# A change to a kernel

A Trainium2 kernel in Tile. Each change is traced through the code before it is run; then its result is given, and at the end why.

## The inputs

From the reference program:

~~~python
D_MODEL = 1024
BATCH = 1
SEQ = 256
DEPTH = 2
N_Q_HEADS = 16
N_KV_HEADS = 4
HEAD_DIM = 64
GROUP = N_Q_HEADS // N_KV_HEADS
WINDOW = 128
BLOCK = 128
ATTN_W = N_Q_HEADS * HEAD_DIM
KV_W = N_KV_HEADS * HEAD_DIM
CONV_W = D_MODEL
CONV_K = 3
REC_W = D_MODEL
REC_HEADS = 4
REC_HEAD_DIM = REC_W // REC_HEADS
REC_CONV_K = 4
LRU_C = 8.0
N_BRANCH = 3
BRANCH_W = D_MODEL
SPLIT_SIZES = (ATTN_W, KV_W, KV_W, CONV_W, CONV_W, CONV_W, REC_W, REC_W, N_BRANCH * D_MODEL)
IN_COLS = ATTN_W + 2 * KV_W + 3 * CONV_W + 2 * REC_W + N_BRANCH * D_MODEL
N_KEYS = 128
N_EXPERTS = N_KEYS * N_KEYS
PEER_HEADS = 8
PEER_TOPK = 16
PEER_KEY_DIM = 256
PEER_HALF = PEER_KEY_DIM // 2
PEER_CHUNK = 128
PLE_DIM = 256
EPS = 1e-6
NEG_INF = -1e30
kernel_name = "hybrid_swa_conv_rglru_peer"
_drawn_inputs = setup_inputs
def setup_inputs(seed: int = 0) -> dict:
    key = jax.random.key(seed)
    ks = jax.random.split(key, 26)
    f32 = jnp.float32
    def nrm(k, shape, scale):
        return jax.random.normal(k, shape, f32) * scale
    a0 = jax.random.uniform(ks[12], (DEPTH, REC_W), f32, 0.9, 0.999) ** (1.0 / LRU_C)
    return {
        "x": nrm(ks[0], (BATCH, SEQ, D_MODEL), 1.0),
        "p": nrm(ks[1], (DEPTH, BATCH, SEQ, PLE_DIM), 1.0),
        "norm_mix": 1.0 + nrm(ks[2], (DEPTH, D_MODEL), 0.02),
        "w_in": nrm(ks[3], (DEPTH, D_MODEL, IN_COLS), D_MODEL ** -0.5),
        "attn_sinks": nrm(ks[4], (DEPTH, N_Q_HEADS), 0.5),
        "conv_w": nrm(ks[5], (DEPTH, CONV_K, CONV_W), CONV_K ** -0.5),
        "rec_conv_w": nrm(ks[6], (DEPTH, REC_CONV_K, REC_W), REC_CONV_K ** -0.5),
        "rec_conv_b": nrm(ks[7], (DEPTH, REC_W), 0.02),
        "w_rgate": nrm(ks[8], (DEPTH, REC_HEADS, REC_HEAD_DIM, REC_HEAD_DIM), REC_HEAD_DIM ** -0.5),
        "b_rgate": nrm(ks[9], (DEPTH, REC_W), 0.02),
        "w_igate": nrm(ks[10], (DEPTH, REC_HEADS, REC_HEAD_DIM, REC_HEAD_DIM), REC_HEAD_DIM ** -0.5),
        "b_igate": nrm(ks[11], (DEPTH, REC_W), 0.02),
        "lru_lambda": jnp.log(a0) - jnp.log1p(-a0),
        "w_branch": nrm(ks[13], (DEPTH, N_BRANCH, BRANCH_W, D_MODEL), BRANCH_W ** -0.5),
        "w_out": nrm(ks[14], (DEPTH, D_MODEL, D_MODEL), D_MODEL ** -0.5),
        "norm_ffn": 1.0 + nrm(ks[15], (DEPTH, D_MODEL), 0.02),
        "w_peer_q": nrm(ks[16], (DEPTH, D_MODEL, PEER_HEADS * PEER_KEY_DIM), D_MODEL ** -0.5),
        "peer_sub_keys": nrm(ks[17], (DEPTH, 2, N_KEYS, PEER_HALF), PEER_HALF ** -0.5),
        "peer_u": nrm(ks[18], (DEPTH, N_EXPERTS, D_MODEL), D_MODEL ** -0.5),
        "peer_v": nrm(ks[19], (DEPTH, N_EXPERTS, D_MODEL), (PEER_HEADS * PEER_TOPK) ** -0.5),
        "norm_ple": 1.0 + nrm(ks[20], (DEPTH, D_MODEL), 0.02),
        "w_ple_gate": nrm(ks[21], (DEPTH, D_MODEL, D_MODEL), D_MODEL ** -0.5),
        "w_ple_proj": nrm(ks[22], (DEPTH, PLE_DIM, D_MODEL), PLE_DIM ** -0.5),
        "norm_final": 1.0 + nrm(ks[23], (D_MODEL,), 0.02),
    }
def setup_inputs(seed=0):
    import zlib
    import numpy as np
    out = dict(_drawn_inputs(seed))
    spreads = {}
    factors = {'attn_sinks': 8.0,
     'b_rgate': 8.0,
     'b_igate': 8.0,
     'norm_ffn': 7.451,
     'norm_ple': 8.0,
     'norm_final': 2.915}
    for name, (base, spread) in spreads.items():
        noise = np.random.default_rng([zlib.crc32(name.encode()), seed]).standard_normal(out[name].shape)
        drawn = base * np.exp(spread * noise) if base else spread * noise
        out[name] = __import__('jax').numpy.asarray(drawn.astype(out[name].dtype))
    for name, factor in factors.items():
        out[name] = (out[name] * factor).astype(out[name].dtype)
    return out
~~~

## The kernel

This version passes the check below.

~~~python
from contextlib import ExitStack
import concourse.bass as bass
import concourse.tile as tile
from concourse import mybir
from concourse._compat import with_exitstack
F32 = mybir.dt.float32
F32R = mybir.dt.float32r
F16 = mybir.dt.float16
I32 = mybir.dt.int32
U32 = mybir.dt.uint32
AF = mybir.ActivationFunctionType
OP = mybir.AluOpType
AX = mybir.AxisListType
PSUM = bass.MemoryType.PSUM
DRAM = bass.MemoryType.DRAM
P = 128
T = 256
KT = 8
NL = 2
HEADS = 8
TOPK = 16
NPAIR = 64
G_START = 10
RUN_AHEAD = 24
TG = 8
GPAD = 16
SG = 16
AHEAD = 200
GS = 2.0 ** 15
EPS = 1e-6
NEG = -1e30
PERM = [0, 4, 1, 5, 2, 6, 3, 7, 8, 12, 9, 13, 10, 14, 11, 15]
ROW_LEN = [16 // (i + 1) for i in range(16)]
ROW_START = [sum(ROW_LEN[:i]) for i in range(16)]
NCAND = sum(ROW_LEN)
C_Q, C_K, C_V = 0, 1024, 1280
C_CB, C_CC, C_CX, C_RX, C_RY, C_G = 1536, 2560, 3584, 4608, 5632, 6656
V_MIX, V_FFN, V_PLE = 0, 8, 16
V_CONV, V_RCONV, V_RB = 24, 48, 80
V_BR, V_BI, V_LAM, V_SINK = 88, 96, 104, 112
V_LAYER = 128
V_FINAL = NL * V_LAYER
V_START = V_FINAL + 8
V_KEYS = V_START + 16
V_ALL = V_KEYS + NL * 256
def plan():
    out = []
    def cols(name, c0, n):
        for c in range(n):
            for k in range(KT):
                out.append((name, k * P, c0 + c * P))
    cols("w_in", C_K, 2)
    cols("q", 0, 8)
    for k in range(KT):
        for m in range(2):
            out.append(("w_in", k * P, C_V + m * P))
    for j in range(0, KT, 2):
        cols("w_in", C_CX + j * P, 2)
        cols("w_in", C_CC + j * P, 2)
        cols("w_in", C_CB + j * P, 2)
    for j in range(0, KT, 2):
        cols("w_in", C_RX + j * P, 2)
        cols("w_in", C_RY + j * P, 2)
    for n in range(3):
        for j in range(0, KT, 2):
            cols("w_in", C_G + n * 1024 + j * P, 2)
            if n == 0:
                for name in ("w_rgate", "w_igate"):
                    for jo in range(2):
                        for ki in range(2):
                            out.append((name, (j // 2, ki * P), jo * P))
            cols("b%d" % n, j * P, 2)
    cols("w_out", 0, 8)
    cols("w_peer_q", 0, 16)
    for c in range(8):
        for k in range(2):
            out.append(("w_ple_proj", k * P, c * P))
    cols("w_ple_gate", 0, 8)
    return out
@with_exitstack
def trunk_kernel(ctx: ExitStack, tc: tile.TileContext, xT, pT, vecs, wmix, wu, wv, outT, dbg=None, layers=NL):
    nc = tc.nc
    pool = lambda name, bufs, **kw: ctx.enter_context(tc.tile_pool(name=name, bufs=bufs, **kw))
    cst = pool("cst", 1)
    raws = pool("raws", 3)
    parts = pool("parts", 3)
    xp = pool("xp", 4)
    act = pool("act", 7)
    big = pool("big", 3)
    work = pool("work", 2)
    small = pool("small", 2)
    psum = pool("psum", 2, space=PSUM)
    dram = pool("dram", 2, space=DRAM)
    def acc_bank(name, shape=(P, 2, T)):
        return psum.tile(list(shape), F32, name=name, tag="acc", bufs=4)
    def mm_bank(name, shape=(P, 2, T)):
        return psum.tile(list(shape), F32, name=name, tag="mm", bufs=2)
    def aux_bank(name, shape=(P, 2, T)):
        return psum.tile(list(shape), F32, name=name, tag="aux", bufs=2)
    h = cst.tile([P, KT, T], F32, name="h")
    vec = cst.tile([P, V_ALL], F32, name="vec")
    first = raws.tile([P, 2048], F32, name="first", tag="raw")
    with tc.high_priority(offset=100000):
        nc.scalar.dma_start(vec[:, :V_KEYS], vecs[:, :V_KEYS])
        nc.sync.dma_start(h[:, 0:2, :], xT[:, 0:2, :])
        nc.sync.dma_start(first[:, 0:512], wmix[0, 0, :, 0:512])
        nc.sync.dma_start(h[:, 2:4, :], xT[:, 2:4, :])
        nc.sync.dma_start(first[:, 512:1024], wmix[0, 0, :, 512:1024])
        nc.sync.dma_start(h[:, 4:8, :], xT[:, 4:8, :])
        nc.sync.dma_start(first[:, 1024:], wmix[0, 0, :, 1024:])
    nc.scalar.dma_start(vec[:, V_KEYS:], vecs[:, V_KEYS:])
    ones = cst.tile([P, P], F32, name="ones")
    nc.gpsimd.memset(ones, 1.0)
    ident = cst.tile([P, P], F32, name="ident")
    nc.gpsimd.affine_select(ident, ones, pattern=[[-1, P]], compare_op=OP.is_equal, fill=0.0, base=0, channel_multiplier=1)
    mask = cst.tile([P, 2, P], F32, name="mask")
    nc.gpsimd.memset(mask, 0.0)
    nc.gpsimd.affine_select(mask[:, 0, :], mask[:, 0, :], pattern=[[1, P]], compare_op=OP.is_gt, fill=NEG, base=0, channel_multiplier=-1)
    nc.gpsimd.affine_select(mask[:, 1, :], mask[:, 1, :], pattern=[[-1, P]], compare_op=OP.is_ge, fill=NEG, base=0, channel_multiplier=1)
    iota_i = cst.tile([P, P, TG], F16, name="iota_i")
    nc.gpsimd.iota(iota_i, pattern=[[1, P], [0, TG]], base=0, channel_multiplier=0, allow_small_or_imprecise_dtypes=True)
    iota_k = cst.tile([P, TOPK], F32, name="iota_k")
    nc.gpsimd.iota(iota_k, pattern=[[1, TOPK]], base=0, channel_multiplier=0, allow_small_or_imprecise_dtypes=True)
    eps = cst.tile([P, 1], F32, name="eps")
    nc.gpsimd.memset(eps, EPS)
    count = [0]
    pool_share = [(1, 4)]
    def split(src, name, cuts=1):
        with tc.high_priority(offset=AHEAD):
            hi = parts.tile([P, 1024], F32R, name=name + "h", tag="hi")
            lo = parts.tile([P, 1024], F32R, name=name + "l", tag="lo")
            a, b = pool_share[0]
            count[0] += 1
            eng = nc.gpsimd if count[0] * a // b != (count[0] - 1) * a // b else nc.vector
            for c in range(cuts):
                s = slice(c * 1024 // cuts, (c + 1) * 1024 // cuts)
                nc.scalar.copy(hi[:, s], src[:, s])
                eng.tensor_sub(lo[:, s], src[:, s], hi[:, s].bitcast(F32))
        return hi, lo
    def load(src, name):
        with tc.high_priority(offset=AHEAD):
            raw = raws.tile([P, 2048], F32, name=name, tag="raw")
            nc.sync.dma_start(raw, src)
        return raw
    class Stream:
        def __init__(self, l):
            self.l, self.n, self.raw, self.cur = l, 0, None, None
        def next(self, w=1):
            if self.n % 16 == 0:
                self.raw = load(wmix[self.l, self.n // 16], "w%d_%d" % (self.l, self.n // 16)) if self.l or self.n else first
            if self.n % 8 == 0:
                o = self.n % 16 * P
                self.cur = split(self.raw[:, o : o + 1024], "w%d_%d" % (self.l, self.n // 8), 1 if self.l or self.n else 2)
            o = self.n % 8 * P
            self.n += w
            return self.cur[0][:, o : o + w * P], self.cur[1][:, o : o + w * P]
    def mm3(out, w, xh, xl, start, stop, **kw):
        nc.tensor.matmul(out, w[0], xh, start=start, stop=False, **kw)
        nc.tensor.matmul(out, w[0], xl, start=False, stop=False, **kw)
        nc.tensor.matmul(out, w[1], xh, start=False, stop=stop, **kw)
    def pair(st, x, name, bank=mm_bank, k=KT):
        ps = bank(name)
        for c in range(2):
            for kt in range(k):
                mm3(ps[:, c, :], st.next(), x[0][:, kt, :], x[1][:, kt, :], kt == 0, kt == k - 1)
        return ps
    def new_x(name):
        return [xp.tile([P, KT, T], F32R, name=name + s, tag="x") for s in "hl"]
    def sumsq(j, sq, name):
        if j == 0:
            nc.scalar.activation(sq, h[:, 0:2, :], AF.Square)
        else:
            t = work.tile([P, 2, T], F32, name=name + "s%d" % j, tag="w2b")
            nc.scalar.activation(t, h[:, j : j + 2, :], AF.Square)
            nc.vector.tensor_add(sq, sq, t)
    def rms(sq, name):
        ps = aux_bank(name + "ps")
        for c in range(2):
            nc.tensor.matmul(ps[:, 0, :], ones, sq[:, c, :], start=c == 0, stop=c == 1)
        rstd = small.tile([P, T], F32, name=name + "r", tag="rstd")
        nc.scalar.activation(rstd, ps[:, 0, :], AF.Sqrt, bias=eps, scale=1.0 / 1024)
        nc.vector.reciprocal(rstd, rstd)
        return rstd
    def norm(g0, name):
        xg = new_x(name + "g")
        sq = work.tile([P, 2, T], F32, name=name + "sq", tag="w2a")
        for k in range(KT):
            g = vec[:, g0 + k : g0 + k + 1]
            nc.scalar.activation(xg[0][:, k, :], h[:, k, :], AF.Copy, scale=g)
            nc.vector.scalar_tensor_tensor(xg[1][:, k, :], h[:, k, :], g, xg[0][:, k, :].bitcast(F32), op0=OP.mult, op1=OP.subtract)
        for k in range(0, KT, 2):
            sumsq(k, sq, name)
        return xg, rms(sq, name)
    def scaled(g0, rstd, name, ks=range(KT), xs=None):
        xs = xs or new_x(name + "s")
        for k in ks:
            g = vec[:, g0 + k : g0 + k + 1]
            t = work.tile([P, T], F32, name=name + "t%d" % k, tag="w2a")
            nc.vector.scalar_tensor_tensor(t, h[:, k, :], g, rstd, op0=OP.mult, op1=OP.mult)
            nc.scalar.copy(xs[0][:, k, :], t)
            nc.vector.tensor_sub(xs[1][:, k, :], t, xs[0][:, k, :].bitcast(F32))
        return xs
    sp4 = cst.tile([P, NL, KT], F32, name="sp4")
    def decay_rates():
        lam = cst.tile([P, NL, KT], F32, name="lam")
        for l in range(NL):
            nc.vector.tensor_copy(lam[:, l, :], vec[:, l * V_LAYER + V_LAM : l * V_LAYER + V_LAM + KT])
        ex = cst.tile([P, NL, KT], F32, name="ex")
        tt = cst.tile([P, NL, KT], F32, name="tt")
        nc.vector.tensor_scalar(ex, lam, -1.0, None, op0=OP.mult)
        nc.vector.tensor_tensor(ex, ex, lam, op=OP.min)
        nc.scalar.activation(ex, ex, AF.Exp)
        nc.vector.tensor_scalar(tt, ex, 2.0, None, op0=OP.add)
        nc.vector.reciprocal(tt, tt)
        nc.vector.tensor_mul(ex, ex, tt)
        s2 = cst.tile([P, NL, KT], F32, name="s2")
        nc.vector.tensor_mul(s2, ex, ex)
        nc.vector.tensor_scalar(tt, s2, 1.0 / 17, 1.0 / 15, op0=OP.mult, op1=OP.add)
        for n in (13, 11, 9, 7, 5, 3, 1):
            nc.vector.tensor_mul(tt, tt, s2)
            nc.vector.tensor_scalar(tt, tt, 1.0 / n, None, op0=OP.add)
        nc.vector.tensor_mul(tt, tt, ex)
        nc.vector.tensor_scalar(sp4, lam, -1.0, 0.0, op0=OP.mult, op1=OP.max)
        nc.vector.scalar_tensor_tensor(sp4, tt, 2.0, sp4, op0=OP.mult, op1=OP.add)
        nc.vector.tensor_scalar(sp4, sp4, -4.0, None, op0=OP.mult)
    def rb(rstd):
        return rstd[:, None, :].to_broadcast([P, 2, T])
    def store(dst, src, n=2):
        nc.scalar.copy(dst[0], src)
        nc.vector.tensor_sub(dst[1], src, dst[0].bitcast(F32))
    def new_big(name, dt=F32, shape=(P, KT, T)):
        return big.tile(list(shape), dt, name=name, tag="big")
    def new_act(name, dt=F32, shape=(P, KT, T)):
        return act.tile(list(shape), dt, name=name, tag="act")
    def t2(name, shape, dt=F32):
        return work.tile(list(shape), dt, name=name, tag="t2", bufs=3)
    def dump(name, ap):
        if dbg and name in dbg:
            nc.sync.dma_start(dbg[name], ap)
    def layer(l):
        V = l * V_LAYER
        st = Stream(l)
        L = "L%d" % l
        pool_share[0] = (1, 4)
        x1g, r1 = norm(V + V_MIX, L + "n1")
        kT = work.tile([P, 2, T], F32, name=L + "kT", tag="wph")
        ps = pair(st, x1g, L + "k")
        nc.vector.tensor_mul(kT, ps, rb(r1))
        qT = new_big(L + "qT")
        for j in range(0, KT, 2):
            ps = pair(st, x1g, L + "q%d" % j)
            nc.vector.tensor_mul(qT[:, j : j + 2, :], ps, rb(r1))
        x1 = scaled(V + V_MIX, r1, L + "n1")
        ps = mm_bank(L + "v", (P, 2, 256))
        for kt in range(KT):
            w = st.next(2)
            for b in range(2):
                s = slice(b * P, (b + 1) * P)
                first, last = kt == 0 and b == 0, kt == KT - 1
                nc.tensor.matmul(ps[:, b, :], x1[0][:, kt, s], w[0], start=first, stop=False, skip_group_check=True)
                nc.tensor.matmul(ps[:, b, :], x1[0][:, kt, s], w[1], start=False, stop=False, skip_group_check=True)
                nc.tensor.matmul(ps[:, b, :], x1[1][:, kt, s], w[0], start=False, stop=last, skip_group_check=True)
        vt = work.tile([P, 2, 256], F32, name=L + "vt", tag="wpl")
        nc.scalar.copy(vt, ps)
        attn = [new_act(L + "at" + s, F32R) for s in "hl"]
        for b in range(2):
            nk = b + 1
            for kt in range(2):
                es, dgs = [], []
                ee = xp.tile([P, 2, 4, nk * P], F32, name=L + "e%d%d" % (b, kt), tag="x")
                for kv in (2 * kt, 2 * kt + 1):
                    n = L + "a%d%d" % (b, kv)
                    r0 = kv % 2 * 64
                    e = ee[:, kv % 2]
                    mx = small.tile([P, 4], F32, name=n + "m", tag="mx", bufs=4)
                    den = small.tile([P, 4], F32, name=n + "d", tag="den", bufs=4)
                    sk = small.tile([P, 4], F32, name=n + "s", tag="sk", bufs=4)
                    sinks = vec[:, V + V_SINK + 8 * kt : V + V_SINK + 8 * kt + 8].rearrange("p (g two) -> p g two", two=2)[:, :, kv % 2]
                    for half in range(nk):
                        sc = aux_bank(n + "sc%d" % half, (P, 4 // nk, nk * P))
                        for gg in range(4 // nk):
                            g = half * 2 + gg
                            nc.tensor.matmul(
                                sc[:, gg, :], qT[r0 : r0 + 64, 4 * kt + g, b * P : (b + 1) * P],
                                kT[r0 : r0 + 64, kt, 0 : nk * P], start=True, stop=True)
                        for gg in range(4 // nk):
                            g = half * 2 + gg
                            nc.vector.tensor_tensor_reduce(
                                e[:, g, :], sc[:, gg, :], mask.rearrange("p a k -> p (a k)")[:, (2 - nk) * P :],
                                0.125, sinks[:, g : g + 1], OP.add, OP.max, mx[:, g : g + 1])
                    nc.vector.tensor_sub(sk, sinks, mx)
                    nc.vector.tensor_scalar(mx, mx, -1.0, None, op0=OP.mult)
                    for g in range(4):
                        nc.scalar.activation(e[:, g, :], e[:, g, :], AF.Exp, bias=mx[:, g : g + 1], accum_out=den[:, g : g + 1])
                    nc.scalar.activation(sk, sk, AF.Exp)
                    nc.vector.tensor_add(den, den, sk)
                    nc.vector.reciprocal(den, den)
                    dg = t2(n + "dg", (P, 4, P))
                    for g in range(4):
                        nc.vector.tensor_scalar(dg[:, g, :], ident, den[:, g : g + 1], None, op0=OP.mult)
                    es.append(e)
                    dgs.append(dg)
                po = acc_bank(L + "ao%d%d" % (b, kt), (P, 4, P))
                for kv in range(2):
                    e, dg = es[kv], dgs[kv]
                    for kb in range(nk):
                        pt = acc_bank(L + "at%d%d%d%d" % (b, kt, kv, kb), (P, 4, P))
                        for g in range(4):
                            nc.tensor.matmul(pt[:, g, :], e[:, g, kb * P : (kb + 1) * P], dg[:, g, :], start=True, stop=True)
                        et = t2(L + "et%d%d%d%d" % (b, kt, kv, kb), (P, 4, P))
                        nc.scalar.copy(et, pt)
                        nc.tensor.matmul(
                            po[kv * 64 : kv * 64 + 64, :, :], vt[:, kb, (2 * kt + kv) * 64 : (2 * kt + kv) * 64 + 64], et,
                            start=kb == 0, stop=kb == nk - 1, skip_group_check=True)
                s = slice(b * P, (b + 1) * P)
                store([a[:, 4 * kt : 4 * kt + 4, s] for a in attn], po)
        conv = [new_act(L + "cv" + s, F32R) for s in "hl"]
        for j in range(0, KT, 2):
            ps = pair(st, x1, L + "cx%d" % j)
            cx = work.tile([P, 2, T], F32, name=L + "cxs%d" % j, tag="w2a")
            nc.scalar.copy(cx, ps)
            pc = work.tile([P, 2, T + 2], F32, name=L + "pc%d" % j, tag="pc", bufs=1)
            nc.gpsimd.memset(pc[:, :, 0:2], 0.0)
            ps = pair(st, x1, L + "cc%d" % j)
            nc.vector.tensor_mul(pc[:, :, 2:], ps, cx)
            y = work.tile([P, 2, T], F32, name=L + "cy%d" % j, tag="w2b")
            for c in range(2):
                w = [vec[:, V + V_CONV + i * KT + j + c : V + V_CONV + i * KT + j + c + 1] for i in range(3)]
                nc.vector.tensor_scalar(y[:, c, :], pc[:, c, 2 : 2 + T], w[2], None, op0=OP.mult)
                for i in (1, 0):
                    nc.vector.scalar_tensor_tensor(y[:, c, :], pc[:, c, i : i + T], w[i], y[:, c, :], op0=OP.mult, op1=OP.add)
            ps = pair(st, x1, L + "cb%d" % j)
            nc.vector.tensor_mul(y, ps, y)
            store([a[:, j : j + 2, :] for a in conv], y)
        if l == 0:
            decay_rates()
        xr = new_act(L + "xr")
        xrp = new_x(L + "xr")
        gy = new_big(L + "gy")
        for j in range(0, KT, 2):
            ps = pair(st, x1, L + "rx%d" % j)
            pr = work.tile([P, 2, T + 3], F32, name=L + "pr%d" % j, tag="pc", bufs=1)
            nc.gpsimd.memset(pr[:, :, 0:3], 0.0)
            nc.scalar.copy(pr[:, :, 3:], ps)
            for c in range(2):
                w = [vec[:, V + V_RCONV + i * KT + j + c : V + V_RCONV + i * KT + j + c + 1] for i in range(4)]
                o = xr[:, j + c, :]
                nc.scalar.activation(o, pr[:, c, 3 : 3 + T], AF.Identity, scale=w[3], bias=vec[:, V + V_RB + j + c : V + V_RB + j + c + 1])
                for i in (2, 1, 0):
                    nc.vector.scalar_tensor_tensor(o, pr[:, c, i : i + T], w[i], o, op0=OP.mult, op1=OP.add)
            store([a[:, j : j + 2, :] for a in xrp], xr[:, j : j + 2, :])
            ps = pair(st, x1, L + "ry%d" % j)
            nc.scalar.activation(gy[:, j : j + 2, :], ps, AF.Gelu_apprx_tanh)
        rg = new_act(L + "rg")
        ig = new_big(L + "ig")
        def rec_gates(hd):
            for gate, bias in ((rg, V_BR), (ig, V_BI)):
                ps = aux_bank(L + "g%d%d" % (hd, bias))
                for jo in range(2):
                    for ki in range(2):
                        mm3(ps[:, jo, :], st.next(), xrp[0][:, 2 * hd + ki, :], xrp[1][:, 2 * hd + ki, :], ki == 0, ki == 1)
                for jo in range(2):
                    j = 2 * hd + jo
                    nc.scalar.activation(gate[:, j, :], ps[:, jo, :], AF.Sigmoid, bias=vec[:, V + bias + j : V + bias + j + 1])
        rc = new_big(L + "rc")
        def rec_decay():
            for j in range(KT):
                nc.scalar.activation(rg[:, j, :], rg[:, j, :], AF.Tanh, scale=sp4[:, l, j : j + 1])
            nc.scalar.activation(rc, rg, AF.Sqrt, scale=-4.0)
        def recur(j):
            s = slice(j, j + 2)
            u = work.tile([P, 2, T], F32, name=L + "ru%d" % j, tag="w2b")
            nc.vector.tensor_scalar(u, rg[:, s], -1.0, 1.0, op0=OP.mult, op1=OP.add)
            for c in range(2):
                nc.vector.reciprocal(u[:, c, :], u[:, c, :])
            nc.gpsimd.tensor_mul(ig[:, s], ig[:, s], xr[:, s])
            nc.gpsimd.tensor_mul(rc[:, s], rc[:, s], ig[:, s])
            nc.vector.tensor_mul(rc[:, s], rc[:, s], u)
            nc.vector.scalar_tensor_tensor(rg[:, s], rg[:, s], 1.0, u, op0=OP.add, op1=OP.mult)
            nc.vector.memset(rg[:, s, 0:1], 0.0)
            f = lambda a: a.rearrange("p k t -> p (k t)")
            nc.vector.tensor_tensor_scan(f(ig[:, s]), f(rg[:, s]), f(rc[:, s]), 0.0, op0=OP.mult, op1=OP.add)
            nc.vector.tensor_mul(gy[:, s], gy[:, s], ig[:, s])
            store([a[:, s] for a in xrp], gy[:, s])
        rec = xrp
        merged = new_act(L + "mg")
        mgp = [new_act(L + "m" + s, F32R) for s in "hl"]
        for n, branch in enumerate((attn, conv, rec)):
            for j in range(0, KT, 2):
                ps = pair(st, x1, L + "mg%d%d" % (n, j))
                g = work.tile([P, 2, T], F32, name=L + "gt%d%d" % (n, j), tag="w2a")
                nc.scalar.activation(g, ps, AF.Sigmoid)
                if n == 0:
                    rec_gates(j // 2)
                ps = pair(st, branch, L + "y%d%d" % (n, j))
                m = merged[:, j : j + 2, :]
                if n == 0:
                    nc.vector.tensor_mul(m, ps, g)
                else:
                    nc.vector.tensor_mul(g, ps, g)
                    nc.vector.tensor_add(m, m, g)
                if n == 1:
                    recur(j)
                if n == 2:
                    store([a[:, j : j + 2, :] for a in mgp], m)
            if n == 0:
                rec_decay()
                pool_share[0] = (0, 1)
            if n == 1:
                pool_share[0] = (1, 4)
        for j in range(0, KT, 2):
            ps = pair(st, mgp, L + "o%d" % j)
            nc.vector.tensor_add(h[:, j : j + 2, :], h[:, j : j + 2, :], ps)
        dump("h1_%d" % l, h)
        pool_share[0] = (1, 1)
        x2g, r2 = norm(V + V_FFN, L + "n2")
        keys = vec[:, V_KEYS + l * 256 : V_KEYS + l * 256 + 256].rearrange("p (a n) -> p a n", a=2)
        tops = work.tile([P, 2, HEADS, 2, TOPK], F32, name=L + "ts", tag="wph")
        topi = work.tile([P, 2, HEADS, 2, TOPK], U32, name=L + "ti", tag="wpl")
        def scores(hd, q):
            sp = aux_bank(L + "sc%d" % hd, (P, 2, 2, P))
            for b in range(2):
                for a in range(2):
                    nc.tensor.matmul(sp[:, b, a, :], q[:, a, b * P : (b + 1) * P], keys[:, a, :], start=True, stop=True)
            sc = work.tile([P, 2, 2, P], F32, name=L + "scs%d" % hd, tag="w2b")
            nc.scalar.copy(sc, sp)
            for b in range(2):
                for a in range(2):
                    s, v, ix = sc[:, b, a, :], tops[:, b, hd, a, :], topi[:, b, hd, a, :]
                    nc.vector.max(v[:, 0:8], s)
                    nc.vector.max_index(ix[:, 0:8], v[:, 0:8], s)
                    nc.vector.match_replace(s, v[:, 0:8], s, -3e38)
                    nc.vector.max(v[:, 8:16], s)
                    nc.vector.max_index(ix[:, 8:16], v[:, 8:16], s)
        last = x2 = None
        for hd in range(HEADS):
            ps = pair(st, x2g, L + "pq%d" % hd)
            q = work.tile([P, 2, T], F32, name=L + "pqs%d" % hd, tag="w2a")
            with tc.high_priority(offset=AHEAD):
                nc.vector.tensor_mul(q, ps, rb(r2))
            if last:
                scores(*last)
            last = (hd, q)
            if 2 <= hd < 6:
                x2 = scaled(V + V_FFN, r2, L + "n2", (2 * hd - 4, 2 * hd - 3), x2)
        gd = dram.tile([T // SG, P, P + GPAD, SG], F32, name=L + "gd", tag="gd")
        routed = []
        starts = vec[:, V_START : V_START + 16]
        def route(b):
            n = L + "r%d" % b
            sm = lambda name, shape=(P, HEADS, TOPK), dt=F32, tag=None: small.tile(list(shape), dt, name=n + name, tag="r" + (tag or name), bufs=1)
            cand = work.tile([P, HEADS, NCAND], F32, name=n + "cand", tag="wph")
            s1, s2_ = tops[:, b, :, 0, :], tops[:, b, :, 1, :]
            for i in range(8):
                w = ROW_LEN[i]
                nc.vector.tensor_add(
                    cand[:, :, ROW_START[i] : ROW_START[i] + w], s1[:, :, i : i + 1].to_broadcast([P, HEADS, w]), s2_[:, :, 0:w])
            nc.vector.tensor_add(cand[:, :, ROW_START[8] : NCAND], s1[:, :, 8:16], s2_[:, :, 0:1].to_broadcast([P, HEADS, 8]))
            best = sm("best")
            pos = sm("pos", dt=U32)
            for hd in range(HEADS):
                s, v, ix = cand[:, hd, :], best[:, hd, :], pos[:, hd, :]
                nc.vector.max(v[:, 0:8], s)
                nc.vector.max_index(ix[:, 0:8], v[:, 0:8], s)
                nc.vector.match_replace(s, v[:, 0:8], s, -3e38)
                nc.vector.max(v[:, 8:16], s)
                nc.vector.max_index(ix[:, 8:16], v[:, 8:16], s)
            posf = sm("posf")
            nc.vector.tensor_copy(posf, pos)
            tp = work.tile([P, 2, HEADS, 2, TOPK], F32, name=n + "tp", tag="wpl")
            ti, pay = tp[:, 0], tp[:, 1]
            nc.vector.tensor_copy(ti, topi[:, b])
            nc.vector.tensor_copy(pay[:, :, :, 0:1], ti[:, :, :, 0:1])
            nc.vector.tensor_sub(pay[:, :, :, 1:], ti[:, :, :, 1:], ti[:, :, :, :-1])
            dst = sm("dst", (P, TOPK))
            nc.vector.memset(dst[:, 0:1], 0.0)
            nc.vector.tensor_sub(dst[:, 1:], starts[:, 1:], starts[:, :-1])
            nc.vector.scalar_tensor_tensor(
                pay[:, :, 0, :], dst[:, None, :].to_broadcast([P, HEADS, TOPK]), 1024.0, pay[:, :, 0, :], op0=OP.mult, op1=OP.add)
            S4 = [P, HEADS, TOPK, TOPK]
            hit = new_big(n + "hit", shape=S4)
            nc.vector.tensor_tensor(hit, posf[:, :, :, None].to_broadcast(S4), starts[:, None, None, :].to_broadcast(S4), op=OP.is_ge)
            nc.vector.tensor_mul(hit, hit, pay[:, :, 0, :][:, :, None, :].to_broadcast(S4))
            code = sm("code")
            nc.vector.tensor_reduce(code, hit, axis=AX.X, op=OP.add)
            ci = sm("ci", dt=I32, tag="pos")
            nc.vector.tensor_copy(ci, code)
            si = sm("si", dt=I32, tag="code")
            nc.vector.tensor_single_scalar(si, ci, 10, op=OP.logical_shift_right)
            nc.vector.tensor_single_scalar(ci, ci, 1023, op=OP.bitwise_and)
            e1 = sm("e1")
            nc.vector.tensor_copy(e1, ci)
            sf = sm("sf")
            nc.vector.tensor_copy(sf, si)
            nc.vector.tensor_sub(sf, posf, sf)
            nc.vector.tensor_tensor(hit, sf[:, :, :, None].to_broadcast(S4), iota_k[:, None, None, :].to_broadcast(S4), op=OP.is_ge)
            nc.vector.tensor_mul(hit, hit, pay[:, :, 1, :][:, :, None, :].to_broadcast(S4))
            e2 = sm("e2")
            nc.vector.tensor_reduce(e2, hit, axis=AX.X, op=OP.add)
            return e1, e2, best
        def soften(b):
            n = L + "r%d" % b
            e1, e2, best = chosen[b]
            gt = small.tile([P, HEADS, TOPK], F32, name=n + "gt", tag="rsf", bufs=1)
            nc.vector.tensor_sub(gt, best, best[:, :, 0:1].to_broadcast([P, HEADS, TOPK]))
            nc.scalar.activation(gt, gt, AF.Exp)
            gs = small.tile([P, HEADS], F32, name=n + "gs", tag="rgs", bufs=1)
            nc.vector.tensor_reduce(gs, gt, axis=AX.X, op=OP.add)
            nc.vector.reciprocal(gs, gs)
            nc.vector.tensor_mul(gt, gt, gs[:, :, None].to_broadcast([P, HEADS, TOPK]))
            chosen[b] = (e1, e2, gt)
        def turn(b):
            n = L + "r%d" % b
            pt = aux_bank(n + "pt", (P, 3, P))
            for i, a in enumerate(chosen[b]):
                nc.tensor.transpose(pt[:, i, :], a.rearrange("p h k -> p (h k)"), ident)
            eT = small.tile([P, 2, P], F16, name=n + "eT", tag="eT", bufs=2)
            nc.vector.tensor_copy(eT, pt[:, 0:2, :])
            g2 = small.tile([P, 2, P], F16, name=n + "g2", tag="g2", bufs=2)
            rest = small.tile([P, P], F32, name=n + "rest", tag="rcode", bufs=1)
            nc.vector.tensor_scalar(rest, pt[:, 2, :], GS, None, op0=OP.mult)
            nc.vector.tensor_copy(g2[:, 0], rest)
            nc.vector.tensor_sub(g2[:, 1], rest, g2[:, 0])
            routed.append((eT, g2))
        def hot(tg):
            eT, g2 = routed[tg // (P // TG)]
            m = L + "t%d" % tg
            o = tg % (P // TG) * TG
            bc = lambda a: a[:, None, o : o + TG].to_broadcast([P, P, TG])
            o1 = t2(m + "o1", (P, P, TG), F16)
            og = xp.tile([P, 3, P, TG], F16, name=m + "og", tag="x")
            nc.vector.tensor_tensor(o1, iota_i, bc(eT[:, 0, :]), op=OP.is_equal)
            nc.vector.tensor_tensor(og[:, 2], iota_i, bc(eT[:, 1, :]), op=OP.is_equal)
            for i in range(2):
                nc.vector.tensor_mul(og[:, i], o1, bc(g2[:, i]))
            return og
        stage = [None]
        def place(tg, og):
            m = L + "t%d" % tg
            if tg * TG % SG == 0:
                stage[0] = new_big(m + "st", shape=(P, P, SG))
            for t4 in range(0, TG, 4):
                pg = aux_bank(m + "pg%d" % t4, (P, 4, P))
                for t in range(4):
                    for i in range(2):
                        nc.tensor.matmul(pg[:, t, :], og[:, 2, :, t4 + t], og[:, i, :, t4 + t], start=i == 0, stop=i == 1)
                to = tg * TG % SG + t4
                nc.scalar.activation(stage[0][:, :, to : to + 4].rearrange("p i t -> p t i"), pg, AF.Copy, scale=1.0 / GS)
            if (tg + 1) * TG % SG == 0:
                nc.sync.dma_start(gd[tg * TG // SG, :, 0:P, :], stage[0])
        acts = {}
        acc = [acc_bank(L + "acc%d" % i) for i in range(4)]
        gread = [None]
        def u_pass(i, between):
            raw = load(wu[l, i], L + "u%d" % i)
            ps = mm_bank(L + "ua%d" % i)
            if i % 4 == 0:
                acts[i // 4] = new_act(L + "act%d" % i, shape=(P, 8, T))
            for e in range(2):
                w = split(raw[:, e * 1024 : (e + 1) * 1024], L + "u%d%d" % (i, e))
                for kt in range(KT):
                    if (e, kt) in ((0, 2), (0, 7), (1, 4)):
                        between(i, e)
                    s = slice(kt * P, (kt + 1) * P)
                    mm3(ps[:, e, :], (w[0][:, s], w[1][:, s]), x2[0][:, kt, :], x2[1][:, kt, :], kt == 0, kt == KT - 1)
            nc.scalar.activation(acts[i // 4][:, i % 4 * 2 : i % 4 * 2 + 2, :], ps, AF.Gelu_apprx_tanh)
        def v_pass(i):
            if i % 4 == 0:
                g = xp.tile([P, T // SG, 8, SG], F32, name=L + "gr%d" % i, tag="x")
                nc.sync.dma_start(g, gd[:, :, 8 * (i // 4) : 8 * (i // 4) + 8, :].rearrange("g p i t -> p g i t"))
                gread[0] = g
            raw = load(wv[l, i], L + "v%d" % i)
            wt = work.tile([P, 2, T], F32, name=L + "wt%d" % i, tag="w2a")
            o = i % 4 * 2
            for e in range(2):
                nc.vector.tensor_mul(
                    wt[:, e, :].rearrange("p (g t) -> p g t", t=SG), acts[i // 4][:, o + e, :].rearrange("p (g t) -> p g t", t=SG),
                    gread[0][:, :, o + e, :])
            wp = [work.tile([P, 2, T], F32R, name=L + "wp%d%s" % (i, s), tag="wp" + s) for s in "hl"]
            store(wp, wt)
            w = [split(raw[:, e * 1024 : (e + 1) * 1024], L + "v%d%d" % (i, e)) for e in range(2)]
            order = [(e, d) for e in range(2) for d in range(KT)]
            if i == NPAIR - 1:
                order = [(e, d) for d in range(KT) for e in range(2)]
            for e, d in order:
                s = slice(d * P, (d + 1) * P)
                mm3(acc[d // 2][:, d % 2, :], (w[e][0][:, s], w[e][1][:, s]), wp[0][:, e, :], wp[1][:, e, :],
                    i == 0 and e == 0 and d % 2 == 0, i == NPAIR - 1 and e == 1, skip_group_check=True)
        chosen = []
        groups = list(range(T // TG))
        hots = []
        def matrix(i, e):
            if i == 0 and e == 1:
                scores(*last)
                chosen.append(route(0))
            if i < G_START:
                return
            if len(hots) > 1 or (hots and not groups):
                place(*hots.pop(0))
            if groups:
                hots.append((groups[0], hot(groups.pop(0))))
        for i in range(NPAIR + RUN_AHEAD):
            if i == RUN_AHEAD:
                pool_share[0] = (1, 4)
            if i == G_START - 3:
                soften(0)
            if i == G_START + 3:
                soften(1)
            if i == G_START - 2:
                turn(0)
                chosen.append(route(1))
            if i == G_START + 4:
                turn(1)
            if i < NPAIR:
                u_pass(i, matrix)
            if i >= RUN_AHEAD:
                assert i > RUN_AHEAD or not hots and not groups
                v_pass(i - RUN_AHEAD)
        for i in range(4):
            nc.vector.tensor_add(h[:, 2 * i : 2 * i + 2, :], h[:, 2 * i : 2 * i + 2, :], acc[i])
        dump("h2_%d" % l, h)
        pt = work.tile([P, 2, T], F32, name=L + "p", tag="w2b")
        nc.sync.dma_start(pt, pT[l])
        pp = [work.tile([P, 2, T], F32R, name=L + "pp" + s, tag="wp" + s) for s in "hl"]
        store(pp, pt)
        proj = new_big(L + "proj")
        for j in range(0, KT, 2):
            ps = pair(st, pp, L + "pj%d" % j, k=2)
            nc.scalar.copy(proj[:, j : j + 2, :], ps)
        x3g, r3 = norm(V + V_PLE, L + "n3")
        for j in range(0, KT, 2):
            ps = pair(st, x3g, L + "pg%d" % j)
            g = work.tile([P, 2, T], F32, name=L + "pgs%d" % j, tag="w2a")
            nc.vector.tensor_mul(g, ps, rb(r3))
            nc.scalar.activation(g, g, AF.Sigmoid)
            nc.vector.tensor_mul(g, g, proj[:, j : j + 2, :])
            nc.vector.tensor_add(h[:, j : j + 2, :], h[:, j : j + 2, :], g)
        dump("h3_%d" % l, h)
    for l in range(layers):
        layer(l)
    sq = work.tile([P, 2, T], F32, name="fsq", tag="w2a")
    for j in range(0, KT, 2):
        sumsq(j, sq, "f")
    rstd = rms(sq, "f")
    o = new_big("fo")
    for k in range(KT):
        nc.vector.scalar_tensor_tensor(o[:, k, :], h[:, k, :], vec[:, V_FINAL + k : V_FINAL + k + 1], rstd, op0=OP.mult, op1=OP.mult)
        if k % 2:
            nc.sync.dma_start(outT[:, k - 1 : k + 1, :], o[:, k - 1 : k + 1, :])
def lay_out(inputs):
    import numpy as np
    a = {k: np.asarray(v) for k, v in inputs.items()}
    f = np.float32
    heads = a["w_in"][:, :, :1024].reshape(NL, 1024, 16, 64)[:, :, PERM].reshape(NL, 1024, 1024)
    battn = a["w_branch"][:, 0].reshape(NL, 16, 64, 1024)[:, PERM].reshape(NL, 1024, 1024)
    mats = {"w_in": a["w_in"], "q": heads, "b0": battn, "b1": a["w_branch"][:, 1], "b2": a["w_branch"][:, 2]}
    order = plan()
    n = len(order) // 16
    wmix = np.empty((NL, n, P, 16, P), f)
    for i, (name, r, c) in enumerate(order):
        m = mats.get(name, a.get(name))
        if isinstance(r, tuple):
            m, r = m[:, r[0]], r[1]
        wmix[:, i // 16, :, i % 16, :] = m[:, r : r + P, c : c + P]
    wu = np.ascontiguousarray(a["peer_u"].reshape(NL, NPAIR, 2, P, KT, P).transpose(0, 1, 5, 2, 4, 3)).reshape(NL, NPAIR, P, 2048)
    wv = np.ascontiguousarray(a["peer_v"].reshape(NL, NPAIR, 2, P, 1024).transpose(0, 1, 3, 2, 4)).reshape(NL, NPAIR, P, 2048)
    vecs = np.empty((P, V_ALL), f)
    def put(c, x):
        x = x.reshape(-1, P).T
        vecs[:, c : c + x.shape[1]] = x
    for l in range(NL):
        V = l * V_LAYER
        for c, name in ((V_MIX, "norm_mix"), (V_FFN, "norm_ffn"), (V_PLE, "norm_ple"), (V_CONV, "conv_w"), (V_RCONV, "rec_conv_w"),
                        (V_RB, "rec_conv_b"), (V_BR, "b_rgate"), (V_BI, "b_igate"), (V_LAM, "lru_lambda")):
            put(V + c, a[name][l])
        vecs[:, V + V_SINK : V + V_SINK + 16] = a["attn_sinks"][l][PERM]
        vecs[:, V_KEYS + l * 256 : V_KEYS + l * 256 + 256] = a["peer_sub_keys"][l].transpose(2, 0, 1).reshape(P, 256)
    put(V_FINAL, a["norm_final"])
    vecs[:, V_START : V_START + 16] = np.array(ROW_START, f)
    xT = np.ascontiguousarray(a["x"].reshape(T, KT, P).transpose(2, 1, 0))
    pT = np.ascontiguousarray(a["p"].reshape(NL, T, 2, P).transpose(0, 3, 2, 1))
    return {"xT": xT, "pT": pT, "vecs": vecs, "wmix": wmix.reshape(NL, n, P, 2048), "wu": wu, "wv": wv}
def kernel(**inputs):
    import numpy as np
    import concourse.bacc as bacc
    from concourse.bass_utils import run_bass_kernel_spmd
    nc = bacc.Bacc("TRN2", target_bir_lowering=False, num_devices=1)
    arrays = lay_out(inputs)
    args = [nc.dram_tensor(k, v.shape, F32, kind="ExternalInput").ap() for k, v in arrays.items()]
    args.append(nc.dram_tensor("outT", (P, KT, T), F32, kind="ExternalOutput").ap())
    with tile.TileContext(nc) as tc:
        trunk_kernel(tc, *args)
    r = run_bass_kernel_spmd(nc, [arrays], core_ids=[0])
    out = np.asarray(r.results[0]["outT"])
    return np.ascontiguousarray(out.transpose(2, 1, 0)).reshape(1, T, 1024)
~~~

## The check

Each version is built for the chip and then run in the instruction-level simulator with its race detector on. The run must end, and the outputs must be finite and agree with the reference within bounds. A version can fail by a data race, a semaphore race, a deadlock, NaN or inf, wrong values, a read of memory that it has not written, or a refusal by the build. The simulator fills memory that was never written with NaN and refuses most reads of bytes that still belong to an earlier tile. Tile gives a tile its slot at its first write; tiles of one tag take their slots in the order in which the code first writes them, while other ready work may be reordered; a deadlock over slots is found when the kernel is built. The race detector takes semaphore waits and drains, with what follows from them, as order. Queue order serves between TensorE's matmuls and transposes, except in the row-tile case below; on another engine it does not order a compute instruction's write after an earlier compute instruction's read, whatever the distance. It also counts as data races, when nothing orders them, two engines on one PSUM bank and 32-partition quadrant, reads included; two matmuls from different row tiles of one tiling mode into one bank and quadrant; and two Pool instructions in which different Q7 cores both read or both write the same 16 partitions, the cores being counted from each operand's start partition. A wait on an engine's compute instruction covers its earlier compute instructions. Most reads of SBUF or PSUM bytes last written under another tensor's name are refused, padding included.

## Change 1, to the kernel above

~~~diff
--- before.py
+++ after.py
@@ -20,7 +20,7 @@
 HEADS = 8
 TOPK = 16
 NPAIR = 64
-G_START = 10
+G_START = 7
 RUN_AHEAD = 24
 TG = 8
 GPAD = 16
@@ -124,7 +124,7 @@
     eps = cst.tile([P, 1], F32, name="eps")
     nc.gpsimd.memset(eps, EPS)
     count = [0]
-    pool_share = [(1, 4)]
+    pool_share = [(0, 1)]
     def split(src, name, cuts=1):
         with tc.high_priority(offset=AHEAD):
             hi = parts.tile([P, 1024], F32R, name=name + "h", tag="hi")
@@ -233,7 +233,7 @@
     def new_act(name, dt=F32, shape=(P, KT, T)):
         return act.tile(list(shape), dt, name=name, tag="act")
     def t2(name, shape, dt=F32):
-        return work.tile(list(shape), dt, name=name, tag="t2", bufs=3)
+        return work.tile(list(shape), dt, name=name, tag="t2", bufs=2)
     def dump(name, ap):
         if dbg and name in dbg:
             nc.sync.dma_start(dbg[name], ap)
@@ -241,7 +241,7 @@
         V = l * V_LAYER
         st = Stream(l)
         L = "L%d" % l
-        pool_share[0] = (1, 4)
+        pool_share[0] = (0, 1)
         x1g, r1 = norm(V + V_MIX, L + "n1")
         kT = work.tile([P, 2, T], F32, name=L + "kT", tag="wph")
         ps = pair(st, x1g, L + "k")
@@ -407,7 +407,7 @@
                 rec_decay()
                 pool_share[0] = (0, 1)
             if n == 1:
-                pool_share[0] = (1, 4)
+                pool_share[0] = (0, 1)
         for j in range(0, KT, 2):
             ps = pair(st, mgp, L + "o%d" % j)
             nc.vector.tensor_add(h[:, j : j + 2, :], h[:, j : j + 2, :], ps)
@@ -448,7 +448,7 @@
         starts = vec[:, V_START : V_START + 16]
         def route(b):
             n = L + "r%d" % b
-            sm = lambda name, shape=(P, HEADS, TOPK), dt=F32, tag=None: small.tile(list(shape), dt, name=n + name, tag="r" + (tag or name), bufs=1)
+            sm = lambda name, shape=(P, HEADS, TOPK), dt=F32, tag=None: small.tile(list(shape), dt, name=n + name, tag="r" + (tag or name), bufs=2 if name in ("best", "e1", "e2", "sf") else 1)
             cand = work.tile([P, HEADS, NCAND], F32, name=n + "cand", tag="wph")
             s1, s2_ = tops[:, b, :, 0, :], tops[:, b, :, 1, :]
             for i in range(8):
@@ -501,7 +501,7 @@
         def soften(b):
             n = L + "r%d" % b
             e1, e2, best = chosen[b]
-            gt = small.tile([P, HEADS, TOPK], F32, name=n + "gt", tag="rsf", bufs=1)
+            gt = small.tile([P, HEADS, TOPK], F32, name=n + "gt", tag="rsf", bufs=2)
             nc.vector.tensor_sub(gt, best, best[:, :, 0:1].to_broadcast([P, HEADS, TOPK]))
             nc.scalar.activation(gt, gt, AF.Exp)
             gs = small.tile([P, HEADS], F32, name=n + "gs", tag="rgs", bufs=1)
@@ -526,13 +526,11 @@
             eT, g2 = routed[tg // (P // TG)]
             m = L + "t%d" % tg
             o = tg % (P // TG) * TG
-            bc = lambda a: a[:, None, o : o + TG].to_broadcast([P, P, TG])
-            o1 = t2(m + "o1", (P, P, TG), F16)
-            og = xp.tile([P, 3, P, TG], F16, name=m + "og", tag="x")
-            nc.vector.tensor_tensor(o1, iota_i, bc(eT[:, 0, :]), op=OP.is_equal)
-            nc.vector.tensor_tensor(og[:, 2], iota_i, bc(eT[:, 1, :]), op=OP.is_equal)
-            for i in range(2):
-                nc.vector.tensor_mul(og[:, i], o1, bc(g2[:, i]))
+            S4 = [P, 2, P, TG]
+            bc = lambda a: a[:, :, None, o : o + TG].to_broadcast(S4)
+            og = xp.tile([P, 4, P, TG], F16, name=m + "og", tag="x")
+            nc.vector.tensor_tensor(og[:, 0:2], iota_i[:, None].to_broadcast(S4), bc(eT), op=OP.is_equal)
+            nc.vector.tensor_mul(og[:, 2:4], og[:, 0:1].to_broadcast(S4), bc(g2))
             return og
         stage = [None]
         def place(tg, og):
@@ -543,11 +541,12 @@
                 pg = aux_bank(m + "pg%d" % t4, (P, 4, P))
                 for t in range(4):
                     for i in range(2):
-                        nc.tensor.matmul(pg[:, t, :], og[:, 2, :, t4 + t], og[:, i, :, t4 + t], start=i == 0, stop=i == 1)
+                        nc.tensor.matmul(pg[:, t, :], og[:, 1, :, t4 + t], og[:, 2 + i, :, t4 + t], start=i == 0, stop=i == 1)
                 to = tg * TG % SG + t4
                 nc.scalar.activation(stage[0][:, :, to : to + 4].rearrange("p i t -> p t i"), pg, AF.Copy, scale=1.0 / GS)
             if (tg + 1) * TG % SG == 0:
-                nc.sync.dma_start(gd[tg * TG // SG, :, 0:P, :], stage[0])
+                with tc.high_priority(offset=2 * AHEAD):
+                    nc.sync.dma_start(gd[tg * TG // SG, :, 0:P, :], stage[0])
         acts = {}
         acc = [acc_bank(L + "acc%d" % i) for i in range(4)]
         gread = [None]
@@ -559,7 +558,7 @@
             for e in range(2):
                 w = split(raw[:, e * 1024 : (e + 1) * 1024], L + "u%d%d" % (i, e))
                 for kt in range(KT):
-                    if (e, kt) in ((0, 2), (0, 7), (1, 4)):
+                    if (e, kt) in ((0, 4), (1, 4)):
                         between(i, e)
                     s = slice(kt * P, (kt + 1) * P)
                     mm3(ps[:, e, :], (w[0][:, s], w[1][:, s]), x2[0][:, kt, :], x2[1][:, kt, :], kt == 0, kt == KT - 1)
@@ -592,7 +591,7 @@
         def matrix(i, e):
             if i == 0 and e == 1:
                 scores(*last)
-                chosen.append(route(0))
+                chosen.extend([route(0), route(1)])
             if i < G_START:
                 return
             if len(hots) > 1 or (hots and not groups):
@@ -600,15 +599,16 @@
             if groups:
                 hots.append((groups[0], hot(groups.pop(0))))
         for i in range(NPAIR + RUN_AHEAD):
-            if i == RUN_AHEAD:
-                pool_share[0] = (1, 4)
+            if i == 10:
+                pool_share[0] = (0, 1)
             if i == G_START - 3:
-                soften(0)
+                with tc.high_priority(offset=3 * AHEAD):
+                    soften(0)
             if i == G_START + 3:
                 soften(1)
             if i == G_START - 2:
-                turn(0)
-                chosen.append(route(1))
+                with tc.high_priority(offset=3 * AHEAD):
+                    turn(0)
             if i == G_START + 4:
                 turn(1)
             if i < NPAIR:
~~~

### Trace

1. The diff, hunk by hunk.
- `G_START` 10 → 7 moves `soften(0)` to trip 4, `turn(0)` to 5, `soften(1)` to 10, `turn(1)` to 11, and the first `hot` to 7.
- Three `pool_share` values become `(0, 1)`; this picks the engine of `tensor_sub` into tag `lo`.
- Tag `t2` goes from 3 slots to 2; its tiles are `dg` and `et`.
- Tags `rbest`, `re1`, `re2`, `rsf` get 2 slots.
- `gt` (tag `rsf`) gets `bufs=2`.
- `hot` drops `o1`; `og` (tag `x`) becomes `[P, 4, P, TG]` F16, written by two instructions.
- `place` reads `og[:, 1]` and `og[:, 2 + i]`; the store to `gd` gains priority.
- `between` is called twice per `u_pass` instead of three times.
- `route(1)` moves next to `route(0)` in trip 0.
- `pool_share` switches to `(0, 1)` at trip 10; `soften(0)` and `turn(0)` gain priority.

2. `pool_share`. With `a = 0` both sides of `count[0] * a // b != (count[0] - 1) * a // b` are 0, so `eng` is `nc.vector`. All operands are SBUF tiles, legal on VectorE. From `pool_share[0] = (1, 1)` to trip 9 GpSimd still does the subtraction. The values do not depend on the engine.

3. Tag `t2`, block `b = 0` (`nk = 1`). The code writes `t2` tiles in the order `dg` (kv 0), `dg` (kv 1), `et` (0,0), `et` (1,0). The two `dg` tiles fill both slots. Can `et` (0,0) get one? The only readers of `dg` (kv 0) are the four `nc.tensor.matmul(pt[:, g, :], e[...], dg[:, g, :], ...)` into `pt` (0,0), which precede `nc.scalar.copy(et, pt)` in the code. That slot is freed and `et` (0,0) takes it. Then `po` is written, `pt` (1,0) frees the second `dg`, and `et` (1,0) takes a free slot. Both `kt = 0` and `kt = 1` run through with two slots.

4. Tag `t2`, block `b = 1`, `kt = 0` (`nk = 2`). The order of first writes in `t2` is `dg0`, `dg1`, `et(0,0)`, `et(0,1)`, `et(1,0)`, `et(1,1)`. Again `dg0` and `dg1` hold both slots. Now `for kb in range(nk)` reads the same `dg` twice: `dg0` feeds `pt(0,0)` and `pt(0,1)`, and `dg1` feeds `pt(1,0)` and `pt(1,1)`. So `et(0,0)` gets a slot only after the matmuls into `pt(0,1)`, or after those into both `pt(1,*)`. In code order these all come after `et(0,0)`.

5. Can the scheduler pull `pt(0,1)` ahead of `et(0,0)`? Tag `acc` has 4 banks, so space is not the obstacle, and its operands `e` and `dg0` are ready. The order within the tag decides. `po = acc_bank(...)` is called first, but it gets its slot at its first write. The first writes in tag `acc` are, in code order: `pt(0,0)`, then `po` through `nc.tensor.matmul(po[kv * 64 : ...], vt[...], et, start=kb == 0, ...)`, then `pt(0,1)`, `pt(1,0)`, `pt(1,1)`. Tiles of one tag are first written in that order, so `pt(0,1)` cannot be written before `po`.

6. The chain, link by link.
- `et(0,0)` needs a `t2` slot.
- A slot needs the release of `dg0` or `dg1`.
- `dg0` needs `pt(0,1)`; `dg1` needs `pt(1,0)` and `pt(1,1)`.
- Each of those follows the first write of `po` in tag `acc`.
- The first write of `po` reads `et(0,0)`.

Could `et(0,0)` take the second slot before `dg1` does? No: `dg1` is written in the first `kv` loop, ahead of every `et` in the tag's order. With three slots `et(0,0)` used the spare one and no link closed. With two, the cycle stands on every schedule, in layer 0, at `b = 1`, `kt = 0`.

7. Both routes in trip 0. `e1`, `e2` and `best` of block 0 live until trips 4 and 5, those of block 1 until trips 10 and 11. Each tag holds two tiles per layer on two slots. Tag `rsf` sees `sf0`, `sf1`, `gt0`, `gt1`; each `sf` is last read inside `route`, so `gt0` and `gt1` find slots, and both declarations say 2. Tag `wph` holds `tops` plus one `cand`, and `cand` of block 0 is released after its `max_index` calls. Tag `wpl` holds `topi` plus one `tp`. In one-slot `rcode`, `code` is last read by `tensor_copy(ci, code)` before `si` is written, and `rest` comes after `si` of block 1 is read. In `rpos`, `pos` is read into `posf` before `ci`. `scores(*last)` fills head 7 for both blocks before either route reads `tops`.

8. Space. `og` is 4 × 128 × 8 × 2 = 8192 bytes, equal to the `new_x` tile of 8 × 256 × 4 = 8192, so tag `x` keeps its size. `t2` gives up one slot of 4 × 128 × 4 = 2048 bytes. Four small tags gain 8 × 16 × 4 = 512 bytes each, 2048 in all. The net change is zero.

9. The new `hot` and `place`. `og[:, 0]` is the one-hot of `eT[:, 0]` (e1) and `og[:, 1]` that of `eT[:, 1]` (e2). `og[:, 2:4]` is `og[:, 0]` times the two parts of `g2`. The input plane 0 and output planes 2 and 3 are disjoint, and every plane is written under the name `og` before `place` reads it. The matmul takes plane 1 as stationary and planes 2 and 3 as moving, the roles the old planes 2, 0 and 1 had. The operands are F16 in SBUF with three free dimensions, and both inputs start at partition 0. Each `t` closes its two-matmul group before the next `start`.

10. The count of `matrix` calls. There are 256 / 8 = 32 groups and two calls per trip from trip 7. Call 1 makes hot 0, call 2 hot 1, call 3 places 0 and makes hot 2. Call 17, in trip 15, makes hot 16, the first to read `routed[1]`, which `turn(1)` appended at trip 11. Call 32 makes hot 31, call 33 places 30, and call 34, in trip 23, places 31. The assert at trip 24 finds both lists empty, and all 16 stores to `gd` precede `v_pass(0)`. Trip 0 has one call with `e == 1`, at (1, 4), so the routes run once. Tag `x` holds two `x2` tiles and at most two `og`, four of four.

11. The priority blocks add no access and remove no dependency. The removed `o1` takes only its own `t2` wait with it.

12. Weighing. Steps 2 and 7 to 11 close: the routing rewrite keeps values, slots and space. The one fault is the slot cycle of steps 4 to 6 between tags `t2` and `acc` in the two-key-block attention. It rests on the first-write order within `acc`; were `pt(0,1)` free to pass `po`, two slots would suffice. Under the stated order it is certain and lies earlier in the program than every other changed place. The forecast is a deadlock over slots, found when the kernel is built.

Verdict before the run: it deadlocks (chance of passing: 10 in 100).

### Result

The version deadlocked.

~~~text
DeadlockException: Deadlock detected!
Tile L0r1dst_5088 (needed by I-5089, InstMemset from kernel.py::476) is waiting for a slot of tag 'rdst' of pool 'small' (bufs=1); all of that tag's slots are held by L0r0dst_5007.
Tile L0et1000_753 (needed by I-754, InstTensorCopy from kernel.py::311) is waiting for a slot of tag 't2' of pool 'work' (bufs=2); all of that tag's slots are held by L0a10dg_715, L0a11dg_742.
Tile L0xrh_1675 (needed by I-1748, InstTensorCopy from kernel.py::229) is waiting for a slot of tag 'x' of pool 'xp' (bufs=4); all of that tag's slots are held by L0e10_692, L0e11_782, L0n1sh_451, L0n1sl_452.
Tile L1pc2_15296 (needed by I-15297, InstMemset from kernel.py::323) is waiting for a slot of tag 'pc' of pool 'work' (bufs=1); all of that tag's slots are held by L1pc0_15104.
Tile w0_57h_2370 (needed by I-2372, InstTensorCopy from kernel.py::137) is waiting for a slot of tag 'hi' of pool 'parts' (bufs=3); all of that tag's slots are held by w0_54h_2276, w0_55h_2310, w0_56h_2340.
Tile w0_31_2525 (needed by I-2526, InstDMACopy from kernel.py::143) is waiting for a slot of tag 'raw' of pool 'raws' (bufs=3); all of that tag's slots are held by w0_28_2338, w0_29_2398, w0_30_2465.
If the tiles on a line above must be live at the same time, raise bufs= for their tag or give some of them another tag.
  line 691, in kernel: with tile.TileContext(nc) as tc:
~~~

## Trying a fix

Steps 4 to 6 found it: `L0et1000_753` waits for `t2` (`bufs=2`), held by `L0a10dg_715` and `L0a11dg_742`. Moving only `et` to the equally large `w2b` slots frees it without the 2048 bytes that step 8 traded away.

~~~diff
--- before.py
+++ after.py
@@ -308,5 +308,5 @@
                         for g in range(4):
                             nc.tensor.matmul(pt[:, g, :], e[:, g, kb * P : (kb + 1) * P], dg[:, g, :], start=True, stop=True)
-                        et = t2(L + "et%d%d%d%d" % (b, kt, kv, kb), (P, 4, P))
+                        et = work.tile([P, 4, P], F32, name=L + "et%d%d%d%d" % (b, kt, kv, kb), tag="w2b")
                         nc.scalar.copy(et, pt)
                         nc.tensor.matmul(
~~~

Both `dg` tiles keep the two `t2` slots, while each `et` takes a `w2b` slot that the earlier `sumsq` tiles release and returns it after its matmul into `po`. The convolution's `y` now queues behind every `et`, but no attention step waits for `y`. Each tile has 2048 bytes, so the space total stays. The remaining risk is a second fault in the routing rewrite, hidden by this build failure; its slot counts appear sound. Chance of passing: 88 in 100.

The patched version passed the check.

The run confirms that `et` outside `t2` cures the fault; the patched version was not run on a chip. The hunks passed together, none tested alone. "each `et` takes a `w2b` slot that the earlier `sumsq` tiles release" holds for only the first two `et` tiles of a layer; later ones reuse slots of earlier `et` tiles. With the patch, the first convolution `y` of a layer can be written only after the layer's last `et` is written and the one before it is released. Tag `w2a` was another possible place, not tried.

## Why change 1 failed

The check's rule decides the case: tiles of one tag are first written in the order in which the code writes them. The message does not name the `acc` link, so it is read from the code. The original kernel has the same attention lines, where a third `t2` slot took `et` beside both `dg` tiles. The build stops under `with tile.TileContext(nc) as tc:`.

On a chip. The build stops while the instructions are being ordered, so no program exists and nothing reaches a chip.

The trace in hindsight. Steps 4 to 6 decided it, and the message prints three of the tiles that they named: `et(0,0)`, `dg0` and `dg1`. Step 12 is false in "lies earlier in the program than every other changed place": `pool_share[0] = (0, 1)` at the head of `layer` already acts on the splits for `k`, `q` and `v`, before the attention. The result settles the doubt of step 12: the build found no schedule that frees a slot with two. The first build stopped before step 7 could be tested; the patched version keeps both routes in trip 0 with their slot counts and passed, which bears that step out and shows that the `rdst` line was no second fault.

To carry over. When `bufs` of a tag is lowered, count the tiles of that tag that are live on each kind of loop trip, above all where a holder is read more than once (here `nk = 2`). Then check whether a holder's last reader must come, by its data or by first-write order in another tag, after a write that needs the waiting tile.
